# A change to a kernel

A Trainium2 kernel in raw Bass. Each change is traced through the code before it is run; then its result is given, and at the end why.

## The inputs

From the reference program:

~~~python
D_MODEL = 1024
BATCH = 1
SEQ = 256
DEPTH = 1
HEAD_DIM = 64
N_HEADS_A = D_MODEL // (2 * HEAD_DIM)
N_HEADS_B = D_MODEL // (2 * HEAD_DIM)
WIDTH_A = N_HEADS_A * HEAD_DIM
WIDTH_B = N_HEADS_B * HEAD_DIM
MIX_WIDTH = WIDTH_A + WIDTH_B
N_IDX_HEADS = 8
IDX_DIM = 64
TOPK_MAX = 256
D_FF = 2816
N_BUCKETS = 32
MAX_DISTANCE = 128
SPARSE_BLOCK = 32
SB_BLOCK = 128
N_SUBLAYERS = 3
N_MOD = 3 * N_SUBLAYERS
EPS = 1e-6
IN_SIZES = [WIDTH_A, WIDTH_A, WIDTH_A, N_IDX_HEADS * IDX_DIM, IDX_DIM, N_IDX_HEADS,
            WIDTH_B, WIDTH_B, WIDTH_B]
IN_COLS = sum(IN_SIZES)
IN_SPLITS = list(np.cumsum(IN_SIZES)[:-1])
FOURIER_GROUPS = 4
FOURIER_WIDTH = D_MODEL // 2
FOURIER_GROUP_DIM = FOURIER_WIDTH // FOURIER_GROUPS
MLA_HEADS = 8
QK_NOPE_DIM = 64
QK_ROPE_DIM = 32
V_HEAD_DIM = (D_MODEL // 2) // MLA_HEADS
Q_LORA_RANK = 384
KV_LORA_RANK = 256
Q_BLOCK = 128
ROPE_THETA = 10000.0
NORM_EPS = 1e-6
N_ADA = 9
SPLIT_1 = FOURIER_WIDTH
SPLIT_2 = SPLIT_1 + Q_LORA_RANK
def setup_inputs(seed=0):
    out = dict(first_inputs(seed))
    for name, value in second_inputs(seed + 1).items():
        if name != "x":
            out[name + "_2"] = value
    return out
def setup_inputs(seed=0):
    import zlib
    import numpy as np
    out = dict(_drawn_inputs(seed))
    spreads = {}
    factors = {'g_out_a': 5.218,
     'g_out_b': 5.179,
     'ada_b_2': 4.914,
     'ffn1_norm_2': 8.0,
     'mix_norm_2': 8.0,
     'q_norm_2': 8.0,
     'w_q_up_2': 8.0,
     'kv_norm_2': 8.0,
     'w_kv_up_2': 3.713,
     'w_mla_out_2': 3.765,
     'ffn2_norm_2': 55.033,
     'final_norm_2': 8.753}
    for name, (base, spread) in spreads.items():
        noise = np.random.default_rng([zlib.crc32(name.encode()), seed]).standard_normal(out[name].shape)
        drawn = base * np.exp(spread * noise) if base else spread * noise
        out[name] = __import__('jax').numpy.asarray(drawn.astype(out[name].dtype))
    for name, factor in factors.items():
        out[name] = (out[name] * factor).astype(out[name].dtype)
    return out
~~~

## The kernel

This version passes the check below. Parts that the changes do not touch are left out, as marked.

~~~python
import itertools
from contextlib import ExitStack
import concourse.bass as bass
from concourse import mybir
F32 = mybir.dt.float32
F32R = mybir.dt.float32r
I32 = mybir.dt.int32
ALU = mybir.AluOpType
ACT = mybir.ActivationFunctionType
AX = mybir.AxisListType
P = 128
D = 1024
S = 256
T = S // P
KD = D // P
F = 2816
FC = 256
NC = F // FC
NB = 512
PIECE = 2048
LO_CUT = 1408
OUT_CUT = 704
H = 8
HALF = H // 2
DH = 64
Q = 32
CAUSAL = 384
TOPK = 64
BUCKETS = 32
# ... lines 30 to 40 left out
QL, KVL = 384, 256
COS = S // 2 + 1
def program(nc, a, out):
    ctx = ExitStack()
    with ctx:
# ... lines 46 to 55 left out
        nT_hi, nT_lo = nT_both[:, :, 0, :], nT_both[:, :, 1, :]
# ... lines 57 to 74 left out
        ident = sb("ident", [P, P])
        ones = sb("ones", [P, P])
# ... lines 77 to 81 left out
        c_act = sb("c_act", [P, 2, KD])
# ... lines 83 to 90 left out
        ps = ctx.enter_context(nc.psum_tensor("ps", [P, 8, NB], F32))
        toe_dram = nc.dram_tensor("toe_scratch", [P * CAUSAL], F32, kind="Internal").ap()
# ... lines 93 to 114 left out
        pick = carve(18688, P)
# ... lines 116 to 134 left out
        toe_rows = carve(0, CAUSAL)
        rel_bc = carve(3072, P // H, H)
        rel_in = carve(4096, H)
# ... lines 138 to 141 left out
        dft = carve(5120, 2, S)
        dftd = carve(6144, 2, P)
# ... lines 144 to 153 left out
        raw_loaded = [sem(f"raw_loaded{s}") for s in range(4)]
        hi_ready = [sem(f"hi_ready{s}") for s in range(4)]
        lo_ready = [sem(f"lo_ready{s}") for s in range(4)]
        w_used = [sem(f"w_used{s}") for s in range(4)]
        small_loaded = sem("small_loaded")
        rel_loaded = sem("rel_loaded")
        x_loaded = sem("x_loaded")
        const_ready = sem("const_ready")
        pool_step = sem("pool_step")
        c_loaded = sem("c_loaded")
        c_ready = sem("c_ready")
        vec_tr = sem("vec_tr")
        vec_ready = sem("vec_ready")
        toe_mm = sem("toe_mm")
        toe_sb = sem("toe_sb")
        toe_stored = sem("toe_stored")
        bias_loaded = sem("bias_loaded")
        rel_ready = sem("rel_ready")
        first_sum, first_mods, first_hi, first_lo = map(
            sem, ["first_sum", "first_mods", "first_hi", "first_lo"])
# ... lines 174 to 177 left out
        pick_ready = sem("pick_ready")
        folded = sem("folded")
        fold_mm = sem("fold_mm")
# ... lines 181 to 189 left out
        n_tr = sem("n_tr")
        n_ready = sem("n_ready")
        n_act = sem("n_act")
        h_half = sem("h_half")
        n_hi = sem("n_hi")
        n_lo = sem("n_lo")
# ... lines 196 to 201 left out
        gate_mm, g_rest, g_sum, u_rest, u_sum = map(sem, ["gate_mm", "g_rest", "g_sum", "u_rest", "u_sum"])
        row_mm, row_silu, row_tr = map(sem, ["row_mm", "row_silu", "row_tr"])
# ... lines 204 to 208 left out
        ki_ready, ki_tr, kiT_ready = map(sem, ["ki_ready", "ki_tr", "kiT_ready"])
        kwT_out, kw_tr = map(sem, ["kwT_out", "kw_tr"])
        idx_mm, idx_relu, idx_acc = map(sem, ["idx_mm", "idx_relu", "idx_acc"])
        score_causal, sel_ready, mask_ready = map(sem, ["score_causal", "sel_ready", "mask_ready"])
        z_mm, z_out, z_abs, z_ln, u_ready, u_masked = map(sem, ["z_mm", "z_out", "z_abs", "z_ln", "u_ready", "u_masked"])
        r_mm, r_out, loga_ready, a_exp, a_masked, ob_mm, ob_out = map(
            sem, ["r_mm", "r_out", "loga_ready", "a_exp", "a_masked", "ob_mm", "ob_out"])
        l_mm, l_out, lmax_ready, p_exp, p_tr, pT_out, oa_mm, oa_out = map(
            sem, ["l_mm", "l_out", "lmax_ready", "p_exp", "p_tr", "pT_out", "oa_mm", "oa_out"])
# ... lines 218 to 225 stand in the diff
        up_out, qk_ready, qk_tr, qkT_out = map(sem, ["up_out", "qk_ready", "qk_tr", "qkT_out"])
        qkT_odd = sem("qkT_odd")
        ya_out, yb_out = map(sem, ["ya_out", "yb_out"])
        s_mm, smax_ready, s_exp, s_scaled, s_tr, sT_out, om_mm = map(
            sem, ["s_mm", "smax_ready", "s_exp", "s_scaled", "s_tr", "sT_out", "om_mm"])
        om_split_hi, om_split_lo = map(sem, ["om_split_hi", "om_split_lo"])
        top_found, top_taken, o_ready, ob_ready = map(sem, ["top_found", "top_taken", "o_ready", "ob_ready"])
# ... lines 233 to 242 left out
        ffn_w = {
# ... lines 244 to 248 left out
        NORM = {"F0": 0, "M1": 1, "F1": 2, "F2": 3, "M2": 4, "F3": 5, "end": 6}
        w1, w2 = a["w_ada"][0], a["ada_w_2"][0]
        ada_steps = {
            "F0": [(w1, 2 * D, 3 * D, 0), (w1, 5 * D, 3 * D, 0)],
            "F1": [(w1, 8 * D, D, 0), (w2, 0, 3 * D, 1)],
# ... lines 254 to 260 stand in the diff
            "F1": [(ADA, 1, 0, 3), (ADA + D, 1, 1, 3)],
            "F2": [(0, 1, 3, 4), (D, 1, 4, 4)],
            "F2 late": [(ADA, 1, 6, 5), (ADA + D, 1, 7, 5)],
        }
        fold_gates = {"F0": [0], "F0 late": [1], "F1": [0, 1], "F2 late": [0], "F3": [0]}
        b1, b2 = a["b_ada"][0], a["ada_b_2"][0]
        gates = {
# ... lines 268 to 270 left out
            "F3": [(0, b2[8 * D:9 * D], 0, None, 0.5)],
        }
        n_gates = {"F0": 0, "F1": 2, "F2": 4, "F3": 5}
        n_vecs = {"F0": 4, "F1": 7, "F2": 8, "F3": 9}
# ... lines 275 to 287 stand in the diff
        w_in = a["w_in"][0].rearrange("(k p) n -> p k n", p=P)
        w_in2 = a["w_in_2"][0].rearrange("(k p) n -> p k n", p=P)
        w_out = a["w_out"][0].rearrange("(k p) n -> p k n", p=P)
# ... lines 291 to 301 left out
        for stage, after in AFTER.items():
# ... lines 303 to 308 left out
        PAIRS = KD // 2
# ... lines 310 to 312 left out
        NORMS = ["F0", "M1", "O1", "F1", "F2", "M2", "O2", "F3"]
        TRB = {"F0": 0, "M1": 8, "O1": 16, "F1": 20, "F2": 28, "M2": 36, "O2": 44, "F3": 48}
        def pairs_of(f):
# ... lines 316 to 322 stand in the diff
                return [(j, i) for j in range(4) for i in range(2)]
            return [(t, pair, i) for t, pair in pairs_of(f) for i in range(2) if (t, pair, i) not in on_act(f)]
        def pair_count(f, t, pair):
            return TRB[f] + pairs_of(f).index((t, pair)) + 1
# ... lines 327 to 341 left out
        def raw(s, n=PIECE):
            return e_raw[:, 0:n] if s == SLOT_E else w_raw[:, s, 0:n]
        def hi(s, n=PIECE):
            return e_hi[:, 0:n] if s == SLOT_E else w_hi[:, s, 0:n]
        def lo(s, n=PIECE):
# ... lines 347 to 360 stand in the diff
                e.wait_ge(s, v)
        def gate_up(f, half, c):
            first = isinstance(c, int) and c == 0
            if half:
                if first:
                    return FIRST_B[f], B0[f] if FIRST_B[f] == SLOT_B else D0[f]
                return SLOT_B, c + (B0[f] if FIRST_B[f] == SLOT_B else B0[f] - 1)
            if first:
                return SLOT_E, E0[f]
            return SLOT_A, c + (A0[f] - 1)
# ... lines 371 to 430 left out
        def _(sp):
# ... lines 432 to 441 left out
            def load_k4(s, use, src, k0, c0, n, nk=4):
                dst = raw(s, nk * n).rearrange("p (k n) -> p k n", n=n)
# ... lines 444 to 446 left out
            def load_gu(f, half, c):
                wg, wu, _ = ffn_w[f]
                s, use = gate_up(f, half, c)
                dst = raw(s).rearrange("p (k g n) -> p k g n", g=2, n=FC)
                raw_free(s, use)
                for g, w in enumerate((wg, wu)):
                    src = w.rearrange("(k p) n -> p k n", p=P)[:, 4 * half:4 * half + 4, bass.ds(c * FC, FC)]
                    sp.dma_start(dst[:, :, g, :], src).then_inc(raw_loaded[s], 16)
            def load_down(f, c):
                s, use = down_piece(f, c)
                src = ffn_w[f][2].rearrange("(c p) n -> p c n", p=P)
                dst = raw(s).rearrange("p (k n) -> p k n", n=D)
                raw_free(s, use)
                for j in range(2):
                    sp.dma_start(dst[:, j], src[:, bass.ds(c * 2 + j, 1), :].rearrange("p a n -> p (a n)")
                                 if not isinstance(c, int) else src[:, c * 2 + j, :]).then_inc(raw_loaded[s], 16)
            def load_ada(f, half, j):
                if half >= len(ada_steps[f]):
                    return
                w, c0, n, _ = ada_steps[f][half]
                src = w.rearrange("(p j) n -> p j n", j=KD)
                wait(sp, ada_done[half], j + n_ada[f])
                settle(j)
                sp.dma_start(ada_raw[:, half, 0:n], src[:, bass.ds(j, 1), c0:c0 + n].rearrange("p a n -> p (a n)")
# ... lines 471 to 477 stand in the diff
                    load_gu(f, 1, 1)
                wait(sp, h_done, 2 * NORM[f])
# ... lines 480 to 503 left out
                if f == "F0":
                    sp.dma_start(gki[:], a["g_kidx"].broadcast_to([P, DH])).then_inc(small_loaded, 16)
                    sp.dma_start(freq[:], a["inv_freq"].broadcast_to([P, 16])).then_inc(small_loaded, 16)
                    sp.dma_start(pos_i[:], a["positions_2"].rearrange("a (t p) -> p (a t)", p=P), allow_slow_non_contiguous=True)\
                        .then_inc(small_loaded, 16)
                for i, (_, b, _, post, _) in enumerate(gates[f]):
                    sp.dma_start(gate_in[:, 0, i, :], b.rearrange("(r q) -> r q", q=Q)).then_inc(gate_vecs, 16)
                    if post is not None:
                        sp.dma_start(gate_in[:, 1, i, :], post.rearrange("(r q) -> r q", q=Q)).then_inc(gate_vecs, 16)
# ... lines 513 to 518 left out
            src = w1.rearrange("(p j) n -> p j n", j=KD)
            def load_first(half, j):
# ... lines 521 to 547 stand in the diff
            def group1(g, half):
                load_k4(*piece1(half, g), w_in, 4 * half, GROUPS1[g][1], NB)
            wkv = a["w_kv_up_2"][0].rearrange("(k p) n -> p k n", p=P)
            def load2(name):
                s, use = piece2(name)
                if name == "kv_up":
                    dst = raw(s).rearrange("p (k n) -> p k n", n=D)
# ... lines 555 to 560 left out
                elif what == "q_up":
                    dst = raw(s, 3 * QL).rearrange("p (k n) -> p k n", n=QL)
# ... lines 563 to 570 left out
            dst = raw(ki_piece[0], KD * 72).rearrange("p (k n) -> p k n", n=72)
            load(*ki_piece, [(dst[:, 4 * j:4 * j + 4], w_in[:, 4 * j:4 * j + 4, 2048:2120]) for j in range(2)])
            for i in range(1, len(GROUPS1)):
                for half in (1, 0):
                    group1(i, half)
                if i == KI + 1:
                    sp.wait_ge(n_lo, TRB["M1"] + 2 * PAIRS)
                    pitch, rows = H * CAUSAL, P // H
                    for p0 in range(0, P, rows):
                        skew = bass.AP(toe_dram.tensor, toe_dram.offset + P - 1 - p0, [[pitch - 1, rows], [CAUSAL, H], [1, S]])
                        sp.dma_start(bias[p0:p0 + rows, :, :], skew).then_inc(bias_loaded, 16)
            for h, n in ((1, 0), (1, 1), (0, 0), (0, 1)):
                load_k4(*out1[h, n], w_out, 4 * h, n * NB, NB)
            sp.wait_ge(oa_mm, 1)
            load_gu("F1", 0, 0)
            load_gu("F1", 1, 0)
            ffn_loads("F1", lambda: load_gu("F2", 0, 0), lambda: load_gu("F2", 1, 0))
            ffn_loads("F2", lambda: load2("uf 0"), lambda: load2("uf 1"))
# ... lines 589 to 596 stand in the diff
                    sp.wait_ge(om_mm, H // 2)
                    load_gu("F3", 0, 0)
            load_gu("F3", 1, 0)
            nothing = lambda: None
            ffn_loads("F3", nothing, nothing)
            sp.wait_ge(lo_ready[SLOT_E], E0["F3"] + 1)
            sp.dma_start(last_gain, a["final_norm_2"].rearrange("(a n) -> a n", a=1).broadcast_to([P, D]))\
                .then_inc(x_loaded, 16)
            for t in range(T):
                sp.wait_ge(y_ready, 24 + 2 * t + 1)
                sp.dma_start(out[0, t * P:(t + 1) * P, :], y_row[:, t, :]).then_inc(out_stored, 16)
            sp.wait_ge(out_stored, 16 * T)
        @block.gpsimd
        def _(pool):
            pool.memset(ones[:], 1.0).then_inc(pool_step, 1)
# ... lines 612 to 687 left out
        def _(act):
            copy = lambda o, i: act.activation(o, i, ACT.Copy)
            def split_hi(s, use, n=PIECE):
                act.wait_ge(raw_loaded[s], use * 32 + 32)
                wait(act, w_used[s], use)
                copy(hi(s, n), raw(s, n)).then_inc(hi_ready[s], 1)
# ... lines 694 to 703 left out
            def norm_hi(f, t, pairs):
                for j in pairs:
# ... lines 706 to 712 stand in the diff
                                           scale=mod_col[:, NORM[f], 0, k:k + 1], bias=mod_col[:, NORM[f], 1, k:k + 1]).then_inc(n_act, 1)
                    cols_ready(act, f, t, j)
                    copy(nT_hi[:, 2 * j:2 * j + 2, cols], nT[:, 2 * j:2 * j + 2, cols]).then_inc(n_hi, 1)
            def output_squares(stage, t):
                for n in range(2):
                    if t and n == 0:
                        act.wait_ge(gated_first, STAGES.index(stage) + 1)
# ... lines 720 to 808 left out
            )):
                at = 0
                for name, n in rows:
                    v = a[name]
                    v = v.rearrange("a b n -> (a b n)") if len(v.shape) == 3 else v.rearrange("a n -> (a n)")
                    act.dma_start(vec_rows[at:at + n, blk, :], v.rearrange("(r q) -> r q", q=P)).then_inc(small_loaded, 16)
# ... lines 815 to 817 left out
            copy(toe_rows, ps[:, 0, 0:CAUSAL]).then_inc(toe_sb, 1)
            for t in range(T):
                norm_square("F0", t)
            silu_c(1)
# ... lines 822 to 837 stand in the diff
                used(act, piece1(0, g))
                for b in range(2):
                    copy(qkT[:, i, 2 * b:2 * b + 2, :],
                         ps[:, 2 * (g % 2) + b, :].rearrange("p (k n) -> p k n", n=S)).then_inc(grp_out, 1)
            def row_group(g, i):
                used(act, piece1(0 if g else 1, g))
                for t in range(T):
                    copy(v_row[:, i, t, :], ps[:, 2 * (g % 2) + t, :]).then_inc(grp_out, 1)
# ... lines 846 to 1021 left out
        def _(dve):
            steps = [0]
            def link(ins):
                steps[0] += 1
                ins.then_inc(dve_step, 1)
                dve.wait_ge(dve_step, steps[0])
            def split_lo(s, use, n=PIECE):
                dve.wait_ge(hi_ready[s], use + 1)
                dve.tensor_tensor(lo(s, n), raw(s, n), hi(s, n).bitcast(F32), ALU.subtract).then_inc(lo_ready[s], 1)
# ... lines 1031 to 1040 left out
            def norm_cols(f, t, pair):
                cols = mod_col[:, NORM[f]]
                dve.wait_ge(n_tr, pair_count(f, t, pair))
                for i in range(2):
                    if (t, pair, i) in on_act(f):
                        continue
                    k = 2 * pair + i
                    dve.tensor_scalar(nT[:, k, t * P:(t + 1) * P], norm_at(f, t, pair, i),
                                      cols[:, 0, k:k + 1], cols[:, 1, k:k + 1], ALU.mult, ALU.add).then_inc(n_ready, 1)
            def norm_lo(f, t, pair):
                k, c = slice(2 * pair, 2 * pair + 2), slice(t * P, (t + 1) * P)
                dve.wait_ge(n_hi, pair_count(f, t, pair))
                dve.tensor_tensor(nT_lo[:, k, c], nT[:, k, c], nT_hi[:, k, c].bitcast(F32), ALU.subtract).then_inc(n_lo, 1)
# ... lines 1054 to 1093 left out
            def ada(f, half, j):
                if half >= len(ada_steps[f]):
                    return
                _, _, n, blk = ada_steps[f][half]
# ... lines 1098 to 1107 left out
            def body(f, c, mods=False, hook=None, extra=None):
                i = FFN.index(f) * NC
                opening = f == "F0" and isinstance(c, int) and c < 3
# ... lines 1111 to 1178 left out
            def updated(stage, t, n):
                v = slice(n * NB, (n + 1) * NB)
                if stage in POST:
                    ins = dve.scalar_tensor_tensor(x_res[:, t, v], y_row[:, t, v], stat[:, 10 + t:11 + t], x_res[:, t, v],
                                                   ALU.mult, ALU.add)
                else:
                    ins = dve.tensor_tensor(x_res[:, t, v], x_res[:, t, v], y_row[:, t, v], ALU.add)
# ... lines 1186 to 1210 left out
            def boundary(stage, next_b=None):
# ... lines 1212 to 1249 left out
                norm_cols(f, 1, 3)
                for pair in range(1, PAIRS):
                    norm_lo(f, 1, pair)
            def vectors():
# ... lines 1254 to 1267 stand in the diff
                    dve.wait_ge(first_loaded[j], 16 * (half + 1))
                    row, c = first_at[half][j], c_act[:, 0, j:j + 1]
# ... lines 1270 to 1279 stand in the diff
                k = slice(4 * half, 4 * half + 4)
                group = f"first {half}"
                dve.wait_ge(fold_mm, FOLDS.index(group) + 1)
                for g in range(P // Q):
                    rows = slice(g * Q, (g + 1) * Q)
                    last = dve.tensor_tensor(mod_col[rows, 0, 1::-1, k],
                                             ps[rows, fold_bank(group), g:Q:P // Q].rearrange("p (m k) -> p m k", k=4),
                                             vec_col[rows, 0, 0:2 * KD].rearrange("p (m k) -> p m k", k=KD)[:, :, k], ALU.add)
# ... lines 1288 to 1327 stand in the diff
            split_lo(*piece1(1, 1))
            used(dve, ki_piece)
            dve.tensor_copy(kwT, ps[0:72, 4, 0:S]).then_inc(kwT_out, 1)
            split_lo(*piece1(0, 1))
# ... lines 1332 to 1336 left out
            dve.tensor_reduce(stat[:, 12:14], ki2[:, :, 0:DH], AX.X, ALU.add).then_inc(ki_sq, 1)
# ... lines 1338 to 1641 left out
        def _(pe):
# ... lines 1643 to 1646 left out
            def weights(s, use):
                pe.wait_ge(lo_ready[s], use + 1)
            def norm_transposes(f, t, pairs=range(PAIRS)):
                for pair in pairs:
                    if f != "F0" and t == 0:
                        if pair < 2:
                            pe.wait_ge(y_ready, 4 * NORM[f] + pair + 1)
                    elif pair % 2 == 0:
                        pe.wait_ge(y_ready, 4 * NORM[f] + 2 * t + pair // 2 + 1)
                    b = norm_bank(f, t, pair)
                    if f != "F0" and t and b in (4, 5):
                        cols_ready(pe, f, 0, b - 4)
                    for i in range(2):
                        k = 2 * pair + i
                        last = pe.transpose(norm_at(f, t, pair, i), y_row[:, t, k * P:(k + 1) * P], ident[:])
                    last.then_inc(n_tr, 1)
# ... lines 1663 to 1665 left out
            def row_group(s, out_banks, n, first_norm=None, k_at=None, nk=4, x=None, start=None, stop=None, tiles=range(T), ks=None):
                for k in ks or range(nk):
                    kk = k_at + k
                    norm_waits(first_norm, tiles, kk)
                    for t in tiles:
                        xh, xl = x or (nT_hi, nT_lo)
                        last = mm3(out_banks[t], xh[:, kk, t * P:(t + 1) * P], xl[:, kk, t * P:(t + 1) * P],
                                   hi(s)[:, k * n:(k + 1) * n], lo(s)[:, k * n:(k + 1) * n],
                                   start=(k == 0 and bool(start)), stop=(k == nk - 1 and bool(stop)))
                return last
            def col_group(s, half, bank, first_norm=None, first_half=0, mid=None, mid_at=1, each=None):
                for k in range(4):
                    kk = 4 * half + k
                    if mid and k == mid_at:
                        mid()
                    norm_waits(first_norm, range(T), kk)
                    for i in range(4):
                        o = ps[:, bank + i // 2, (i % 2) * S:(i % 2 + 1) * S]
                        cols = slice(k * NB + i * P, k * NB + (i + 1) * P)
                        pe.matmul(o, hi(s)[:, cols], nT_hi[:, kk, :], start=(half == first_half and k == 0 and i % 2 == 0),
                                  stop=False, skip_group_check=True)
                        pe.matmul(o, hi(s)[:, cols], nT_lo[:, kk, :], start=False, stop=False, skip_group_check=True)
                        last = pe.matmul(o, lo(s)[:, cols], nT_hi[:, kk, :], start=False,
                                         stop=(half != first_half and k == 3), skip_group_check=True)
                        if each:
                            each()
                return last
            def gate_up_half(f, half, c, mid=None, each=None):
# ... lines 1694 to 1698 left out
                for blocks in ((range(2), range(2, 4)) if half else (range(4),)):
# ... lines 1700 to 1703 left out
                    for k in range(4):
                        kk = 4 * half + k
                        for i in blocks:
                            cols = slice(k * NB + i * P, k * NB + (i + 1) * P)
                            last = pe.matmul(ps[:, i, 0:S], lo(s)[:, cols], nT_hi[:, kk, :], start=False, stop=(kk == KD - 1),
                                             skip_group_check=True)
# ... lines 1710 to 1782 left out
            def first_rows(f, pieces, n, banks):
                for t in range(T):
                    if t == 0:
                        norm_transposes(f, t)
                    for half, (s, use) in enumerate(pieces):
                        weights(s, use)
                        o = [ps[:, b, 0:n] for b in banks]
                        if t:
                            row_group(s, o, n, f, 4 * half, start=(half == 0), stop=(half == 1), tiles=(t,)).then_inc(w_used[s], 1)
                            continue
                        if half:
                            first_tile(f, s, o[0], n, 1, [2])
                            norm_transposes(f, 1)
                        last = first_tile(f, s, o[0], n, half, [3] if half else [0, 1])
                    if t == 0:
                        last.then_inc(row_mm, 1)
            def row_transposes(f):
                pe.wait_ge(h_ready, NC * FFN.index(f) + 1)
                for j in range(2):
                    for t in range(T):
                        last = pe.transpose(ps[:, turned_bank(f), j * S + t * P:j * S + (t + 1) * P], h_act[:, t, j * P:(j + 1) * P], ident[:])
                last.then_inc(row_tr, 1)
            def sum_folds(f):
# ... lines 1806 to 1812 left out
                last.then_inc(fold_mm, 1)
            def first_fold(half):
                group = f"first {half}"
                pe.wait_ge(folded, folded_to(group))
                pe.matmul(ps[:, fold_bank(group), 0:Q], pick, folds[:, half, :], start=True, stop=True).then_inc(fold_mm, 1)
            def first_row(half, j):
# ... lines 1819 to 1870 stand in the diff
                    opening()
                else:
                    first_rows(f, [gate_up(f, half, 0) for half in range(2)], NB, [row_bank(f, t) for t in range(T)])
                    body(f, 1, mid=lambda: row_transposes(f))
                with pe.Fori(2, NC - 2) as c:
                    body(f, c)
# ... lines 1877 to 1905 stand in the diff
            def group_half(g, half, mid=None):
                s, use = piece1(half, g)
                weights(s, use)
                col_group(s, half, 2 * (g % 2), None, 1 if g >= KI else 0, mid).then_inc(w_used[s], 1)
            def value_half(g, half):
                s, use = piece1(half, g)
                weights(s, use)
                row_group(s, [ps[:, 2 * (g % 2) + t, :] for t in range(T)], NB, None, 4 * half,
                          start=(half == 1), stop=(half == 0)).then_inc(w_used[s], 1)
# ... lines 1915 to 1939 left out
            for h in range(H):
# ... lines 1941 to 1945 left out
                pe.matmul(ps[:, 4 + h % 4, S:CAUSAL], q[:, 0:P], k[:, 0:P], start=True, stop=True,
                          skip_group_check=True).then_inc(idx_mm, 1)
# ... lines 1948 to 1954 left out
            for h in range(H):
# ... lines 1956 to 1961 left out
                pe.matmul(ps[:, 4 + h % 4, S:CAUSAL], k[:, P:S], q[:, P:S], start=True, stop=True,
                          skip_group_check=True).then_inc(z_mm, 1)
# ... lines 1964 to 1967 left out
            for h in range(H):
# ... lines 1969 to 1976 left out
                pe.matmul(b[:, P:S], ones[:], e_sb[:, h, S:CAUSAL], start=False, stop=True,
                          skip_group_check=True).then_inc(r_mm, 1)
            def logits(heads):
                for h in heads:
# ... lines 1981 to 1986 left out
                    pe.matmul(ps[:, 4 + h % 4, S:CAUSAL], q[:, 0:P], k[:, 0:P], start=True, stop=True,
                              skip_group_check=True).then_inc(l_mm, 1)
# ... lines 1989 to 2050 left out
            def half2(name, n, banks, first_norm=None):
# ... lines 2052 to 2054 left out
                row_group(s, [ps[:, b, 0:n] for b in banks], n, first_norm, 4 * h, start=(h == 0), stop=(h == 1))\
                    .then_inc(w_used[s], 1)
# ... lines 2057 to 2065 left out
            pe.wait_ge(gate_small, n_gates["F3"])
            pe.wait_ge(lat_ready, 4)
            for k in range(5):
                for t in range(T):
# ... lines 2070 to 2076 stand in the diff
                    last = pe.matmul(ps[:, g // 2, (g % 2) * S:(g % 2 + 1) * S], uf[:, k, g * P:(g + 1) * P], dft[:, k, :],
                                     start=(k == 0), stop=(k == 1), skip_group_check=True)
                if g % 2:
                    last.then_inc(cu_mm, 1)
# ... lines 2081 to 2083 left out
            pe.wait_ge(cu_out, 2)
# ... lines 2085 to 2252 left out
~~~

## The check

Each version is built for the chip and then run in the instruction-level simulator with its race detector on. The run must end, and the outputs must be finite and agree with the reference within bounds. A version can fail by a data race, a semaphore race, a deadlock, NaN or inf, wrong values, a read of memory that it has not written, or a refusal by the build. The simulator fills memory that was never written with NaN and refuses most reads of bytes that still belong to an earlier tile. The race detector takes semaphore waits and drains, with what follows from them, as order. Queue order serves between TensorE's matmuls and transposes, except in the row-tile case below; on another engine it does not order a compute instruction's write after an earlier compute instruction's read, whatever the distance. It also counts as data races, when nothing orders them, two engines on one PSUM bank and 32-partition quadrant, reads included; two matmuls from different row tiles of one tiling mode into one bank and quadrant; and two Pool instructions in which different Q7 cores both read or both write the same 16 partitions, the cores being counted from each operand's start partition. A wait on an engine's compute instruction covers its earlier compute instructions. Most reads of SBUF or PSUM bytes last written under another tensor's name are refused, padding included.

## Change 1, to the kernel above

~~~diff
--- before.py
+++ after.py
@@ -218,8 +218,8 @@
         osq_done = sem("osq_done")
         pT_dve = sem("pT_dve")
         q_scaled = sem("q_scaled")
-        dft_loaded, cu_mm, cu_out, f_mm, f_sin, f_out, f_hi, f_lo = map(
-            sem, ["dft_loaded", "cu_mm", "cu_out", "f_mm", "f_sin", "f_out", "f_hi", "f_lo"])
+        part_loaded, cu_mm, cu_out, f_mm, f_sin, f_out, f_hi, f_lo = map(
+            sem, ["part_loaded", "cu_mm", "cu_out", "f_mm", "f_sin", "f_out", "f_hi", "f_lo"])
         trig_arg, trig_done = map(sem, ["trig_arg", "trig_done"])
         lat_sq, lat_ready, lat_tr, lat_out, lat_hi, lat_lo = map(
             sem, ["lat_sq", "lat_ready", "lat_tr", "lat_out", "lat_hi", "lat_lo"])
@@ -254,7 +254,7 @@
             "F2": [(w2, 3 * D, 3 * D, 1), (w2, 6 * D, 2 * D, 1)],
             "F3": [(w2, 8 * D, D, 1)],
         }
-        FOLDS = ["first 0", "rows 0", "first 1", "rows 1", "F0", "F0 late", "F1", "F2", "F2 late", "F3"]
+        FOLDS = ["rows 0", "first 0", "rows 1", "first 1", "F0", "F0 late", "F1", "F2", "F2 late", "F3"]
         fold_cols = {
             "F0": [(D, 0, 3, 1), (2 * D, 0, 4, 1)],
             "F0 late": [(4 * D, 0, 6, 2), (5 * D, 0, 7, 2)],
@@ -275,13 +275,14 @@
         gate_uses = {"F0": (0, 1), "M1": (1, 1), "F1": (0, 2), "F2": (0, 3), "M2": (1, 2), "F3": (0, 4)}
         def fold_bank(group):
             if group in FOLDS[:4]:
-                return (0, 1, 5, 4)[FOLDS.index(group)]
+                return (0, 1, 4, 5)[FOLDS.index(group)]
             return 7 if group.endswith("late") else 3
         def gate_bank(group):
             return 6 if group.endswith("late") else 2
         n_ada = {"F0": 0, "F1": 8, "F2": 16, "F3": 24}
-        ON_DVE = [0, 1, 2, 3]
-        ON_PE = [4, 5, 6, 7]
+        ON_DVE = [[0, 1, 2, 3, 4, 5, 6], [0, 1, 4, 5, 6]]
+        ON_PE = [[7], [2, 3, 7]]
+        OPENERS = [(half, c) for half in range(2) for c in range(2)]
         def folded_to(group):
             return len([g for g in FOLDS[:FOLDS.index(group) + 1] if not g.startswith("rows")])
         gain_at = {1: (0, 80), 2: (0, 88), 3: (1, 72), 4: (1, 80), 5: (1, 88)}
@@ -316,7 +317,7 @@
             return HALF_PAIRS if f == "F0" else ALL_PAIRS
         def on_act(f):
             if f == "F0":
-                return [(0, pair, i) for pair in (0, 2) for i in range(2)]
+                return [(1, pair, i) for pair in range(PAIRS) for i in range(2)]
             return [] if f in ("O1", "O2") else ON_ACT
         def on_dve(f):
             if f in ("O1", "O2"):
@@ -347,14 +348,14 @@
             return e_lo[:, 0:n] if s == SLOT_E else w_lo[:, s, 0:n]
         def norm_bank(f, t, pair):
             if f == "F0":
-                return ((2, 5, 4, 6), (5, 3, 7, 7))[t][pair]
+                return 4 + t + 2 * (pair // 2)
             if f in ("F1", "F3"):
                 return ((4, 5, 6, 7), (2, 3, 4, 5))[t][pair]
             return ((4, 5, 2, 3), (6, 7, 4, 5))[t][pair]
         def norm_at(f, t, pair, i):
             if f != "F0" and (t, pair, i) == (0, 0, 1):
                 return ps[:, 1, 0:P]
-            at = (2 if f == "F0" and (t, pair) in ((1, 0), (0, 2), (1, 3)) else 0) + i
+            at = (2 * (pair % 2) if f == "F0" else 0) + i
             return ps[:, norm_bank(f, t, pair), at * P:(at + 1) * P]
         def wait(e, s, v):
             if not (isinstance(v, int) and v <= 0):
@@ -471,7 +472,7 @@
                              if not isinstance(j, int) else src[:, j, c0:c0 + n]).then_inc(ada_loaded[half], 16)
             def ffn_loads(f, next_e, next_b):
                 if f == "F0":
-                    sp.wait_ge(first_sum, 2 * len(ON_DVE))
+                    sp.wait_ge(first_sum, len(ON_DVE[0]) + len(ON_DVE[1]))
                     sp.wait_ge(fold_mm, FOLDS.index("rows 1") + 1)
                 else:
                     load_gu(f, 0, 1)
@@ -521,27 +522,33 @@
                 dst = first_at[half][j].rearrange("p (m n) -> p m n", n=NB)
                 cols = src[:, j, 0:2 * D].rearrange("p (m n) -> p m n", n=D)[:, :, half * NB:(half + 1) * NB]
                 sp.dma_start(dst, cols).then_inc(first_loaded[j], 16)
+            def load_opener(half):
+                s, _ = gate_up("F0", half, 0)
+                dst = raw(s).rearrange("p (k g n) -> p k g n", g=2, n=FC)
+                for part in range(2):
+                    k = slice(2 * part, 2 * part + 2)
+                    for g, w in enumerate(ffn_w["F0"][:2]):
+                        cols = w.rearrange("(k p) n -> p k n", p=P)[:, 4 * half:4 * half + 4, 0:FC]
+                        sp.dma_start(dst[:, k, g, :], cols[:, k]).then_inc(raw_loaded[s] if part else part_loaded, 16)
             for j in range(4):
                 load_first(0, j)
             for t in range(T):
                 sp.dma_start(x_res[:, t, :], a["x"][0, t * P:(t + 1) * P, :]).then_inc(x_loaded, 16)
             for j in range(4, KD):
                 load_first(0, j)
-            load_gu("F0", 0, 0)
+            load_opener(0)
             load_gu("F0", 0, 1)
-            for j in range(2):
-                sp.wait_ge(first_sum, j + 1)
-                load_first(1, j)
-            sp.wait_ge(toe_sb, 1)
-            sp.dma_start(toe_dram.rearrange("(p n) -> p n", p=P), toe_rows).then_inc(toe_stored, 16)
-            for j in range(2, KD):
-                if j in ON_DVE:
+            for j in range(KD):
+                if j in ON_DVE[0]:
                     sp.wait_ge(first_sum, j + 1)
                 else:
                     sp.wait_ge(fold_mm, FOLDS.index("rows 0") + 1)
                 load_first(1, j)
-            load_gu("F0", 1, 0)
-            sp.wait_ge(first_sum, len(ON_DVE) + 2)
+            sp.wait_ge(first_hi, 1)
+            load_opener(1)
+            sp.wait_ge(toe_sb, 1)
+            sp.dma_start(toe_dram.rearrange("(p n) -> p n", p=P), toe_rows).then_inc(toe_stored, 16)
+            sp.wait_ge(first_sum, len(ON_DVE[0]) + 2)
             load_gu("F0", 1, 1)
             load_down("F0", 0)
             load_gu("F0", 0, 2)
@@ -589,8 +596,8 @@
             load2("q 0")
             load2("q 1")
             sp.wait_ge(h_done, 2 * NORM["M2"])
-            sp.dma_start(dft[:], a["dft_s"].rearrange("(k p) n -> p k n", p=P)).then_inc(dft_loaded, 16)
-            sp.dma_start(dftd[:], a["dft_d"].rearrange("p (k n) -> p k n", n=P)).then_inc(dft_loaded, 16)
+            sp.dma_start(dft[:], a["dft_s"].rearrange("(k p) n -> p k n", p=P)).then_inc(part_loaded, 16)
+            sp.dma_start(dftd[:], a["dft_d"].rearrange("p (k n) -> p k n", n=P)).then_inc(part_loaded, 16)
             for name in ORDER2[4:]:
                 load2(name)
                 if name == "out 0 1":
@@ -706,7 +713,7 @@
                     cols = slice(t * P, (t + 1) * P)
                     mine = [i for i in range(2) if (t, j, i) in on_act(f)]
                     if mine:
-                        act.wait_ge(n_tr, pair_count(f, t, j))
+                        act.wait_ge(n_tr, pair_count(f, t, j | 1 if f == "F0" else j))
                         for i in mine:
                             k = 2 * j + i
                             act.activation(nT[:, k, cols], norm_at(f, t, j, i), ACT.Identity,
@@ -822,16 +829,18 @@
             for t in range(T):
                 rms_ready(act, f"F0 {t}")
                 act.activation(y_row[:, t, :], x_res[:, t, :], ACT.Copy, scale=stat[:, 8 + t:9 + t]).then_inc(y_ready, 2)
+            def opener_hi(half, c):
+                s, use = gate_up("F0", half, c)
+                act.wait_ge(raw_loaded[s] if c else part_loaded, 32 if c else 32 * half + 32)
+                copy(hi(s)[:, 0:D], raw(s)[:, 0:D]).then_inc(first_hi, 1)
+                act.wait_ge(raw_loaded[s], use * 32 + 32)
+                copy(hi(s)[:, D:PIECE], raw(s)[:, D:PIECE]).then_inc(hi_ready[s], 1)
             for half in range(2):
-                s, use = gate_up("F0", half, 0)
+                opener_hi(half, 0)
                 act.wait_ge(first_mods, half + 1)
-                norm_hi("F0", 0, [2 * half])
-                act.wait_ge(raw_loaded[s], use * 32 + 32)
-                copy(hi(s)[:, 0:D], raw(s)[:, 0:D]).then_inc(first_hi, 1)
-                norm_hi("F0", 0, [2 * half + 1])
-                copy(hi(s)[:, D:PIECE], raw(s)[:, D:PIECE]).then_inc(hi_ready[s], 1)
-                norm_hi("F0", 1, [2 * half, 2 * half + 1])
-                split_hi(*gate_up("F0", half, 1))
+                for t in range(T):
+                    norm_hi("F0", t, range(2 * half, 2 * half + 2))
+                opener_hi(half, 1)
             ffn("F0", piece1(0, 0), piece1(1, 0))
             boundary("F0")
             def transposed_group(g, i):
@@ -1254,14 +1263,6 @@
                 dve.wait_ge(vec_tr, 1)
                 for b in range(2):
                     dve.tensor_copy(vec_col[:, b, 0:VECS[b]], ps[:, 7, b * P:b * P + VECS[b]]).then_inc(vec_ready, 1)
-            dve.wait_ge(rel_loaded, 32)
-            dve.tensor_copy(rel_bc[0:BUCKETS], rel_in[0:BUCKETS, :].rearrange("p (o h) -> p o h", o=1)
-                            .broadcast_to([BUCKETS, P // H, H])).then_inc(rel_ready, 1)
-            dve.wait_ge(const_ready, 2)
-            link(dve.tensor_reduce(pick[:, 0:Q], ident[:].rearrange("p (r q) -> p q r", q=Q), AX.X, ALU.add))
-            dve.tensor_copy(pick[:, Q:P].rearrange("p (r q) -> p r q", q=Q),
-                            pick[:, 0:Q].rearrange("p (o q) -> p o q", o=1).broadcast_to([P, P // Q - 1, Q])).then_inc(pick_ready, 1)
-            dve.wait_ge(c_ready, 1)
             first_sums = first_acc.rearrange("p m n -> p (m n)")
             def first_rows(half, js):
                 for j in js:
@@ -1270,10 +1271,10 @@
                     if j == 0:
                         dve.tensor_scalar(first_sums, row, c, None, ALU.mult).then_inc(first_sum, 1)
                         continue
-                    dve.wait_ge(first_sum, len(ON_DVE) * half + j)
+                    dve.wait_ge(first_sum, len(ON_DVE[0]) * half + ON_DVE[half].index(j))
                     dve.scalar_tensor_tensor(first_sums, row, c, first_sums, ALU.mult, ALU.add).then_inc(first_sum, 1)
             def first_fold(half):
-                dve.wait_ge(first_sum, len(ON_DVE) * (half + 1))
+                dve.wait_ge(first_sum, len(ON_DVE[0]) * half + len(ON_DVE[half]))
                 dve.tensor_reduce(folds[:, half, :], first_sums.rearrange("p (r q) -> p r q", q=Q), AX.X, ALU.add,
                                   apply_transpose=True).then_inc(folded, 1)
             def first_folded(half):
@@ -1288,40 +1289,47 @@
                 link(last)
             def first_out(half):
                 k = slice(4 * half, 4 * half + 4)
-                dve.wait_ge(fold_mm, FOLDS.index(f"rows {half}") + 1)
                 link(dve.tensor_tensor(mod_col[:, 0, 1::-1, k], mod_col[:, 0, 1::-1, k],
                                        ps[:, fold_bank(f"rows {half}"), 0:KD].rearrange("p (m k) -> p m k", k=4), ALU.add))
                 dve.scalar_tensor_tensor(mod_col[:, 0, 0, k], mod_col[:, 0, 0, k], 1.0,
                                          vec_col[:, 0, 72 + 4 * half:76 + 4 * half], ALU.add, ALU.mult).then_inc(first_mods, 1)
-            def first_split(half):
-                s, use = gate_up("F0", half, 0)
-                a, b = 2 * half, 2 * half + 1
-                dve.wait_ge(first_mods, half + 1)
-                norm_cols("F0", 0, b)
-                norm_cols("F0", 1, a)
-                norm_lo("F0", 0, a)
-                norm_cols("F0", 1, b)
-                dve.wait_ge(first_hi, half + 1)
+            def opener_lo(half, c):
+                s, use = gate_up("F0", half, c)
+                dve.wait_ge(first_hi, OPENERS.index((half, c)) + 1)
                 dve.tensor_tensor(lo(s)[:, 0:D], raw(s)[:, 0:D], hi(s)[:, 0:D].bitcast(F32), ALU.subtract).then_inc(first_lo, 1)
-                norm_lo("F0", 0, b)
                 dve.wait_ge(hi_ready[s], use + 1)
                 dve.tensor_tensor(lo(s)[:, D:PIECE], raw(s)[:, D:PIECE], hi(s)[:, D:PIECE].bitcast(F32), ALU.subtract)\
                     .then_inc(lo_ready[s], 1)
-                norm_lo("F0", 1, a)
-                norm_lo("F0", 1, b)
-                split_lo(*gate_up("F0", half, 1))
-            first_rows(0, ON_DVE)
-            first_fold(0)
-            vectors()
-            dve.wait_ge(vec_ready, 2)
-            first_folded(0)
-            first_out(0)
-            first_split(0)
-            first_rows(1, ON_DVE)
-            first_fold(1)
-            first_folded(1)
-            first_out(1)
-            first_split(1)
+            def opening(half):
+                first_fold(half)
+                if half == 0:
+                    vectors()
+                    dve.wait_ge(vec_ready, 2)
+                first_folded(half)
+                first_out(half)
+                dve.wait_ge(first_mods, half + 1)
+                pairs = (2 * half, 2 * half + 1)
+                for pair in pairs:
+                    norm_cols("F0", 0, pair)
+                for pair in pairs:
+                    norm_lo("F0", 0, pair)
+                opener_lo(half, 0)
+                for pair in pairs:
+                    norm_lo("F0", 1, pair)
+                opener_lo(half, 1)
+            dve.wait_ge(c_ready, 1)
+            first_rows(0, range(0, 2))
+            dve.wait_ge(rel_loaded, 32)
+            dve.tensor_copy(rel_bc[0:BUCKETS], rel_in[0:BUCKETS, :].rearrange("p (o h) -> p o h", o=1)
+                            .broadcast_to([BUCKETS, P // H, H])).then_inc(rel_ready, 1)
+            dve.wait_ge(const_ready, 2)
+            link(dve.tensor_reduce(pick[:, 0:Q], ident[:].rearrange("p (r q) -> p q r", q=Q), AX.X, ALU.add))
+            dve.tensor_copy(pick[:, Q:P].rearrange("p (r q) -> p r q", q=Q),
+                            pick[:, 0:Q].rearrange("p (o q) -> p o q", o=1).broadcast_to([P, P // Q - 1, Q])).then_inc(pick_ready, 1)
+            first_rows(0, ON_DVE[0][2:])
+            opening(0)
+            first_rows(1, ON_DVE[1])
+            opening(1)
             ffn("F0", piece1(0, 0))
             boundary("F0", piece1(1, 0))
             split_lo(*ki_piece, KD * 72)
@@ -1819,52 +1827,67 @@
                 pe.wait_ge(first_loaded[j], 16 * (half + 1))
                 for k in range(KD):
                     last = pe.matmul(ps[:, fold_bank(f"rows {half}"), k:k + 1], first_at[half][j][:, k * P:(k + 1) * P],
-                                     c_act[:, 0, j:j + 1], start=(j == ON_PE[0] and k == 0), stop=(j == ON_PE[-1]),
+                                     c_act[:, 0, j:j + 1], start=(j == ON_PE[half][0] and k == 0), stop=(j == ON_PE[half][-1]),
                                      skip_group_check=True)
-                    if k == KD - 1 and j == ON_PE[-1]:
+                    if k == KD - 1 and j == ON_PE[half][-1]:
                         last.then_inc(fold_mm, 1)
                     yield
-            def first_row_sums():
-                for j in ON_PE[:-1]:
-                    yield from first_row(1, j)
             def opening():
-                row_sums, called = first_row_sums(), itertools.count()
-                def between():
-                    if next(called) >= 8:
-                        for _ in range(3):
-                            next(row_sums, None)
-                for half in range(2):
+                def rows_of(half):
                     s, use = gate_up("F0", half, 0)
-                    o = [ps[:, t, :] for t in range(T)]
+                    pairs = (2 * half, 2 * half + 1)
+                    def products(t, part, x, w):
+                        for k in (2 * part, 2 * part + 1):
+                            last = pe.matmul(ps[:, t, :], x[:, 4 * half + k, t * P:(t + 1) * P], w(s)[:, k * NB:(k + 1) * NB],
+                                             start=(half == 0 and k == 0 and x is nT_hi and w is hi),
+                                             stop=(half == 1 and k == 3 and ((x is nT_lo) if t else (w is lo))), skip_group_check=True)
+                        return last
+                    pe.wait_ge(first_hi, 2 * half + 1)
+                    pe.wait_ge(n_hi, pair_count("F0", 0, pairs[0]))
+                    products(0, 0, nT_hi, hi)
+                    pe.wait_ge(hi_ready[s], use + 1)
+                    pe.wait_ge(n_hi, pair_count("F0", 0, pairs[1]))
+                    products(0, 1, nT_hi, hi)
                     for part in range(2):
-                        pair = 2 * half + part
-                        if part:
-                            pe.wait_ge(hi_ready[s], use + 1)
-                        else:
-                            pe.wait_ge(first_hi, half + 1)
-                        for x, ready in ((nT_hi, n_hi), (nT_lo, n_lo)):
-                            pe.wait_ge(ready, pair_count("F0", 0, pair))
-                            for k in (2 * part, 2 * part + 1):
-                                pe.matmul(o[0], x[:, 4 * half + k, 0:P], hi(s)[:, k * NB:(k + 1) * NB],
-                                          start=(half == 0 and k == 0 and ready is n_hi), stop=False, skip_group_check=True)
-                    for k in range(4):
-                        if k == 0:
-                            pe.wait_ge(first_lo, half + 1)
-                        if k == 2:
-                            weights(s, use)
-                        last = pe.matmul(o[0], nT_hi[:, 4 * half + k, 0:P], lo(s)[:, k * NB:(k + 1) * NB],
-                                         start=False, stop=(half == 1 and k == 3), skip_group_check=True)
+                        pe.wait_ge(n_lo, pair_count("F0", 0, pairs[part]))
+                        products(0, part, nT_lo, hi)
+                    pe.wait_ge(first_lo, 2 * half + 1)
+                    products(0, 0, nT_hi, lo)
+                    for part in range(2):
+                        pe.wait_ge(n_hi, pair_count("F0", 1, pairs[part]))
+                        products(1, part, nT_hi, hi)
+                    weights(s, use)
+                    last = products(0, 1, nT_hi, lo)
                     if half:
                         last.then_inc(row_mm, 1)
-                    row_group(s, o, NB, "F0", 4 * half, start=(half == 0), stop=(half == 1), tiles=(1,)).then_inc(w_used[s], 1)
-                    if half == 0:
-                        gate_up_half("F0", 0, 1, each=between)
-                        for _ in row_sums:
+                    for part in range(2):
+                        products(1, part, nT_hi, lo)
+                    for part in range(2):
+                        pe.wait_ge(n_lo, pair_count("F0", 1, pairs[part]))
+                        last = products(1, part, nT_lo, hi)
+                    last.then_inc(w_used[s], 1)
+                def cols_of(half, mid=None, each=None):
+                    s, use = gate_up("F0", half, 1)
+                    def between():
+                        weights(s, use)
+                        if mid:
+                            mid()
+                    pe.wait_ge(first_lo, 2 * half + 2)
+                    col_group(s, half, 2, mid=between, mid_at=2, each=each).then_inc(w_used[s], 1)
+                early = itertools.chain(*(first_row(1, j) for j in ON_PE[1][:-1]))
+                called = itertools.count()
+                def row_sums():
+                    i = next(called)
+                    for _ in range(2 if i < 6 else 1):
+                        next(early, None)
+                    if i == 9:
+                        for _ in first_row(1, ON_PE[1][-1]):
                             pass
                         first_fold(1)
-                        for _ in first_row(1, ON_PE[-1]):
-                            pass
-                gate_up_half("F0", 1, 1, mid=lambda: row_transposes("F0"))
+                rows_of(0)
+                cols_of(0, each=row_sums)
+                rows_of(1)
+                cols_of(1, mid=lambda: row_transposes("F0"))
                 downs("F0", 1)
             def ffn(f):
                 if f == "F0":
@@ -1877,29 +1900,32 @@
                 body(f, NC - 2)
                 body(f, NC - 1, first=lambda: sum_folds(f))
                 last_downs(f)
+            def spin(n):
+                for _ in range(n):
+                    pe.matmul(ps[:, 2, 0:P], ident[:], ones[:], start=True, stop=True, skip_group_check=True)
             pe.wait_ge(const_ready, 2)
             pe.wait_ge(rel_ready, 1)
             pe.matmul(ps[:, 0, 0:CAUSAL], rel_bc[0:BUCKETS].rearrange("p r h -> p (r h)"), onehot[0:BUCKETS, :],
                       start=True, stop=True).then_inc(toe_mm, 1)
+            spin(12)
             pe.wait_ge(small_loaded, SMALL)
             for b in range(2):
                 last = pe.transpose(ps[:, 7, b * P:b * P + VECS[b]], vec_rows[0:VECS[b], b, :], ident[0:VECS[b], 0:VECS[b]])
             last.then_inc(vec_tr, 1)
+            spin(12)
             pe.wait_ge(pick_ready, 1)
             pe.wait_ge(toe_sb, 1)
             pe.wait_ge(c_ready, 1)
-            for j in ON_PE:
-                if j == ON_PE[1]:
-                    first_fold(0)
-                if j == ON_PE[-1]:
-                    for t in range(T):
-                        norm_transposes("F0", t, range(2))
+            norm_transposes("F0", 0, range(2))
+            for j in ON_PE[0]:
                 for _ in first_row(0, j):
                     pass
+            first_fold(0)
+            norm_transposes("F0", 1, range(2))
             norm_transposes("F0", 0, range(2, PAIRS))
             pe.wait_ge(vec_ready, 2)
             norm_transposes("F0", 1, range(2, PAIRS))
-            pe.wait_ge(first_mods, 1)
+            spin(5)
             ffn("F0")
             def group_free(g):
                 wait(pe, grp_out, 2 * (g - 1))
@@ -2070,7 +2096,7 @@
                     last = pe.transpose(ps[:, (6, 6, 7, 7, 5)[k], (k % 2) * S + t * P:(k % 2) * S + (t + 1) * P],
                                         lat[:, t, k * P:(k + 1) * P], ident[:])
             last.then_inc(lat_tr, 1)
-            pe.wait_ge(dft_loaded, 32)
+            pe.wait_ge(part_loaded, 96)
             pe.wait_ge(grp_out, 20)
             for g in range(4):
                 for k in range(2):
~~~

### Trace

1. The diff by hunk:
   - `dft_loaded` becomes `part_loaded`.
   - `FOLDS` puts rows before first. Banks are rows 0→0, first 0→1, rows 1→4, first 1→5.
   - `ON_DVE` and `ON_PE` are per half, and `OPENERS` is new.
   - F0's `on_act` is now all of tile 1. F0 `norm_bank`/`norm_at` become bank 4+t+2*(pair//2), quarter 2*(pair%2)+i.
   - SP: `ffn_loads` threshold, `load_opener`, load order, toe store moved later, dft increments.
   - ACT: `j | 1`, `opener_hi`.
   - DVE: rel/pick work moved after two row sums, `opener_lo`, `opening`.
   - PE: `first_row` flags, `rows_of`, `cols_of`, `row_sums`, `spin` into bank 2, transpose order, wait for 96.

2. `fold_mm` order. PE runs `first_row(0, 7)` (value 1), then `first_fold(0)` (2). In `cols_of(0)` it runs `first_row(1, 7)` (3), then `first_fold(1)` (4). `FOLDS` gives 1, 2, 3, 4. `folded_to` gives 1 for first 0 and 2 for first 1. DVE's `first_folded` waits for 2 and 4, so the deleted rows wait in `first_out` is covered by PE's earlier instruction.

3. Row sums on DVE. Half 0 uses j=0..6 and `first_sum` ends at 7. j=2 after the split waits for 7*0+2=2, which j=0,1 gave. Half 1 uses [0,1,4,5,6]: j=4 waits for 7+2=9, j=6 for 11, and the fold waits for 12. j=0 of half 1 overwrites `first_sums` read by the earlier reduce. That write follows the wait for `fold_mm` 2, which PE gives only after `folded` 1, so it is ordered.

4. Row sums on PE. `early` holds j=2,3: 16 yields. Calls 0..5 take 2 each (12), and calls 6..9 take one each (16). At call 9, j=7 adds 8 matmuls and then the fold. `each` is called 4*4=16 times, so call 9 exists. The start flag is j=2, k=0 and the stop flag is j=7. In half 0, j=7 is both first and last. Every j is covered once per half.

5. Does SP reload a first buffer too soon? `load_first(1, j)` waits for `first_sum` j+1 for j≤6 and `fold_mm` 1 for j=7, each the reader of that j in half 0. The definition of `first_at` is left out, but the earlier waits have the same j-to-j form. The load of (1,1) waits for 9, meaning j=0,1 of half 1, the same two as before. `ffn_loads` waits for 12 and for `fold_mm` 3, after PE has read 2, 3 and 7.

6. That threshold no longer covers `first_fold(1)`, which reads `folds` and `pick`, nor the DVE reduce of `first_acc`. Could `ada_raw` loads overwrite them? `folds` and `pick` serve later folds too. The place of `first_acc` is left out. The printed waits serve the `first_at` rows, so nothing printed shows an overlap.

7. `part_loaded`. Half 0 part 0 brings 32, and ACT waits for 32. SP waits for `first_hi` 1, which ACT gives after that wait, before half 1 brings 64. Dft brings 96, after `h_done`, and PE waits for 96. The increments cannot be confused. `raw_loaded[s]` still gets 2*16=32 per opener. Part 0 fills k=0,1, elements 0..1023, exactly `[:, 0:D]`.

8. `first_hi` and `first_lo`. ACT gives (0,0),(0,1),(1,0),(1,1), the same as `OPENERS`. DVE's `opener_lo` follows that order. PE waits for 2*half+1 and 2*half+2. In `cols_of`, k=0,1 read columns below 1024, covered by `first_lo`. `mid_at=2` calls `weights` before k=2.

9. Norm counts. PE transposes (0,0),(0,1),(1,0),(1,1),(0,2),(0,3),(1,2),(1,3), the order that half-by-half pairs used before. `n_hi` on ACT and `n_lo` on DVE follow the same order. `cols_ready` is left out, but the old table already had pairs wholly on ACT and wholly on DVE.

10. Two pairs now share a PSUM bank. The Trainium skill's PSUM page says that two engines in one bank and quadrant collide, whatever the columns. ACT waits for `j | 1`, so both pairs of bank 5 or 7 are written. DVE's `norm_cols("F0", 0, 0)` waits only for `n_tr` 1 while pair 1 also goes to bank 4. Is there a race? DVE has already waited for `fold_mm` 2, and PE issued the two bank 4 pairs before `first_row(0, 7)`. Half 1's bank 6 pairs precede `fold_mm` 4. The collision is excluded.

11. Bank reuse.
    - Bank 0: toe is read by ACT, and PE waits for `toe_sb` before rows 0. `rows_of(0)` waits for `n_hi` 1, which follows `first_mods` 1 and the DVE reads of banks 0 and 1, so the dropped PE wait for `first_mods` is replaced.
    - Bank 4: rows 1 start after PE waited for `n_lo` of tile 0.
    - Bank 5: first 1 comes after `n_hi` of tile 1, hence after ACT's reads.
    - Bank 7: tile 1 pairs 2,3 follow `vec_ready` 2.
    - Bank 2: `spin` results are unread, and `col_group` restarts with a start flag on i%2==0.

12. `spin` reads `ident` and `ones`. `ones` is Pool's first memset and PE waits for `const_ready` 2. The `const_ready` increments are left out. If they are Pool's, as they appear, they come later and cover the memset. Operands are fp32 in SBUF and the output is 128 columns in one bank, which is legal.

13. `products` flags. Tile 0 starts at half 0, k=0, hi/hi, its first matmul, and stops at hi/lo k=3, its last. Tile 1 starts likewise and stops at lo/hi k=3, its last. Each part has all three products: hi/hi, lo/hi, hi/lo. `row_mm` is on tile 0's last matmul and `w_used` on tile 1's last.

14. Deadlock search. DVE waits for `c_ready` before `rel_ready`. Does `c_ready` need toe? Only `silu_c(1)` follows the toe copy, so the first silu stands before it in lines left out. PE then needs `toe_sb`, `y_ready` and `folded` 1. DVE reaches `first_fold(0)` before `vectors`, whose `vec_tr` PE gave earlier. Of the opener's loads, SP's wait for `first_hi` 1 needs only part 0 of half 0, already issued. PE at call 9 needs `folded` 2, so DVE needs `first_hi` 2 and the half 1 rows, all issued before `load_opener(1)`. `opener_hi(1, 0)` needs `part_loaded` 64, which SP issues after `first_sum` 7 and `fold_mm` 1. No cycle.

15. Moved writes. `opener_hi(0, 0)` writes `e_hi` before the wait for `first_mods`. Its other uses this early are not printed. `load_opener` drops `raw_free`, harmless for a first use. The later toe store reads `toe_rows` after `toe_sb`. The `toe_stored` wait is left out and unchanged.

16. Weighing: no fault follows from the printed lines. The riskiest new access is DVE's read of bank 4 on a one-pair count, closed by `fold_mm` 2 in `first_folded`. What remains open is hidden aliasing of `first_acc` or `e_hi`, which could appear as a data race. The forecast is a pass.

Verdict before the run: it passes the check (chance of passing: 77 in 100).

### Result

The version passed the check. It also gave the right result on a Trainium2 chip.

## Why change 1 passed

A near version failed with a data race:

~~~text
PsumBankConflict: PSUM bank conflict (core 0): Activation READ(ps) and the earlier PE WRITE(ps) both use PSUM bank 5, partitions 0-31, and nothing orders them: the earlier instruction is PE instruction #44 and engine Activation is only synchronized with PE instructions through #42.
Prior Instruction I-3455 :  PE Matmult out=[dt.float32@ps_set+2944:[[4096, 128], [1, 128]]] in=[dt.float32@ident_set:[[128, 128], [1, 128]], dt.float32@y_row_set+1408:[[2048, 128], [1, 128]]] start_tensor_calc=True stop_tensor_calc=True is_transpose=True tile_size=(128, 128) tile_position=(0, 0)  update:S[n_tr]++1
[cut]
~~~

From that version to this one:

~~~diff
--- before.py
+++ after.py
@@ -714,5 +714,5 @@
                     mine = [i for i in range(2) if (t, j, i) in on_act(f)]
                     if mine:
-                        act.wait_ge(n_tr, pair_count(f, t, j))
+                        act.wait_ge(n_tr, pair_count(f, t, j | 1 if f == "F0" else j))
                         for i in mine:
                             k = 2 * j + i
~~~

For F0, `norm_bank` returns `4 + t + 2 * (pair // 2)`, so tile 1's pairs 0 and 1 share bank 5, and `on_act` gives both to ACT. If ACT waits for pair 0 alone, its read can meet PE's transposes of pair 1.

The message shows this. `ps_set+2944` is 5*512+384, bank 5's last quarter, and `y_row_set+1408` is 1024+384, block k=3 of tile 1: the second transpose of pair 1. ACT was ordered only through PE #42, while the write is #44. Reading another quarter does not help. The message counts bank 5, partitions 0-31, and the Trainium skill's PSUM page says that two engines in one bank and quadrant at once collide, even at disjoint columns.

The line `act.wait_ge(n_tr, pair_count(f, t, j | 1 if f == "F0" else j))` makes the wait for pair 0 a wait for pair 1, whose `n_tr` increment sits on its last transpose. In half 0 nothing earlier covers this: `first_mods` reaches back to `first_fold(0)`, and PE issues tile 1's first two pairs after it.

DVE needs no such widening in bank 4. Tile 0's first two pairs precede `first_fold(0)`, whose `fold_mm` value DVE awaits.

The trace in hindsight. The forecast was right. Step 10 decided it: it asked about two pairs in one bank and closed the ACT side with `j | 1` and the DVE side with `fold_mm` 2. Step 16 ranked DVE's bank 4 read as the riskiest access; the near run shows that ACT's bank 5 read hung on one line. Steps 6 and 15 rested on the unseen places of `first_acc` and `e_hi`, step 12 on unseen `const_ready` increments, and steps 9 and 14 partly on left-out lines. The pass settles these for the simulator's checks, and the chip run gave the right result.

To carry over. When transposes of several pairs are packed into one PSUM bank, check that each reader on another engine waits for the last write into that bank and quadrant, not just for the columns that it reads.
